# A change to a kernel

A Trainium2 kernel in raw Bass. Each change is traced through the code before it is run; then its result is given, and at the end why.

## The inputs

From the reference program:

~~~python
D_MODEL = 1024
BATCH = 1
SEQ = 512
DEPTH = 1
POOL_WINDOWS = (2, 4, 8, 16)
N_POOL_GROUPS = len(POOL_WINDOWS)
POOL_WIDTH = D_MODEL
POOL_GROUP = POOL_WIDTH // N_POOL_GROUPS
HEAD_DIM = 64
N_Q_HEADS = D_MODEL // HEAD_DIM
N_KV_HEADS = 2
GQA_GROUP = N_Q_HEADS // N_KV_HEADS
WINDOW = 128
BLOCK = 128
ROPE_DIM = HEAD_DIM // 4
ROPE_THETA = 500000.0
Q_WIDTH = N_Q_HEADS * HEAD_DIM
KV_WIDTH = N_KV_HEADS * HEAD_DIM
D_FF = 2816
CONV_WIDTH = 3
EPS = 1e-6
IN_WIDTH = POOL_WIDTH + Q_WIDTH + 2 * KV_WIDTH + 2 * D_MODEL
N_META = 16
GRID_W = 64
DN_HEADS = 4
DN_HEAD_DIM = 128
DN_WIDTH = DN_HEADS * DN_HEAD_DIM
DN_CHUNK = 64
CONV_W = 5
AT_Q_HEADS = 8
AT_KV_HEADS = 2
AT_HEAD_DIM = 64
AT_WIDTH = AT_Q_HEADS * AT_HEAD_DIM
AT_KV_WIDTH = AT_KV_HEADS * AT_HEAD_DIM
Q_BLOCK = 128
ROPE_THETA_2 = 10000.0
ROPE_AXIS_DIM = AT_HEAD_DIM // 2
D_FF_2 = 4 * D_MODEL
MIX_WIDTH = DN_WIDTH + AT_WIDTH
IN_COLS = 4 * DN_WIDTH + 4 * DN_HEADS + AT_WIDTH + 2 * AT_KV_WIDTH
def setup_inputs(seed=0):
    out = dict(first_inputs(seed))
    for name, value in second_inputs(seed + 1).items():
        if name != "x":
            out[name + "_2"] = value
    return out
def setup_inputs(seed=0):
    import zlib
    import numpy as np
    out = dict(_drawn_inputs(seed))
    spreads = {}
    factors = {'q_norm': 8.0,
     'k_norm': 8.0,
     'sinks': 53.69,
     'conv_b': 3.098,
     'dn_out_norm_2': 11.736,
     'q_norm_2': 24.29,
     'k_norm_2': 24.654,
     'norm_mix_pre_2': 2.869,
     'norm_mix_post_2': 4.116,
     'norm_mlp_pre_2': 15.132,
     'norm_mlp_post_2': 57.929}
    for name, (base, spread) in spreads.items():
        noise = np.random.default_rng([zlib.crc32(name.encode()), seed]).standard_normal(out[name].shape)
        drawn = base * np.exp(spread * noise) if base else spread * noise
        out[name] = __import__('jax').numpy.asarray(drawn.astype(out[name].dtype))
    for name, factor in factors.items():
        out[name] = (out[name] * factor).astype(out[name].dtype)
    return out
~~~

## The kernel

This version passes the check below. Parts that the changes do not touch are left out, as marked.

~~~python
from contextlib import ExitStack
import concourse.bass as bass
import numpy as np
from concourse import mybir
P = 128
F32 = mybir.dt.float32
F32R = mybir.dt.float32r
I32 = mybir.dt.int32
ALU = mybir.AluOpType
ACT = mybir.ActivationFunctionType
AX = mybir.AxisListType.X
T = 512
META = 16
L = META + T
HALF = L // 2
D = 1024
KT = D // P
# ... lines 18 to 125 left out
def in_order(meta, real, engine=""):
# ... lines 127 to 129 left out
class Steps:
    def __init__(self, eng, sem, base=0):
        self.eng, self.sem, self.base, self.n = eng, sem, base, 0
    def __call__(self, ins):
        ins.then_inc(self.sem, 1)
        self.n += 1
    def settle(self):
        self.eng.wait_ge(self.sem, self.base + self.n)
def build(nc, w_stream, w_ba, x_t, vec, cst, cst1, cst2, pos, out):
    ctx = ExitStack()
    with ctx:
# ... lines 141 to 144 left out
        ps = ctx.enter_context(nc.psum_tensor("ps", [P, 8, 512], F32))
# ... lines 146 to 155 left out
        ones = sb("ones", [P, P])
        AC = 22080
# ... lines 158 to 204 left out
        n_sq = nrm(2, L)
        n_h = nrm(2, L)
        n_rs = arena[:, AC - 5 * L:AC - 4 * L]
# ... lines 208 to 229 left out
        ar.at = p4
        lane = [{n: ar(4, P) for n in ("EM", "QE", "QD", "AT", "X", "Y", "P")} for _ in range(2)]
        ST = [ar(4, P) for _ in range(2)]
        head_sq = [lane[0][n].rearrange("p a b -> p (a b)") for n in ("EM", "X", "Y", "P")]
        tz = arena[:, ar.at:ar.at + T]
        ar = Area()
        M2 = ar(FT2, T)
        rb = ar(4, T)
        F2 = arena[:, 0:8 * T].rearrange("p (a b) -> p a b", b=T)
        bat = x5[0:16, 1, 0:L]
        wba32 = n_sq.rearrange("p a b -> p (a b)")[:, 0:KT * 16].rearrange("p (a b) -> p a b", b=16)
        wba_hi, wba_lo = (g[:].rearrange("p a b -> p (a b)")[:, 0:KT * P].rearrange("p (a b) -> p a b", b=P) for g in (g_hi, g_lo))
# ... lines 242 to 248 stand in the diff
                 "ba_split ba_done t2_read k2_act k2_side k2_sqrt k2_dve kb2_done kb2_ready v2_turned v2_ready "
                 "dn_act dn_dve dn_c c_act dn_sq dn_ss dn_sqrt dn_ready "
                 "s2_ready mx2_ready e2_ready p2_ready pT2_ready pT2_copied o2_done o2_read "
                 "ba_ready gc_done tab_ready on_sq on_ss on_rs mix_read "
                 "v_loaded c_loaded x_loaded0 x_loaded1 misc_loaded c2_loaded ba_loaded ones_ready out_done fold_ready").split()
        S = {n: sem(n) for n in names}
        dn_pe = [sem(f"dn_pe{i}") for i in range(2)]
        dn_v = [sem(f"dn_v{i}") for i in range(2)]
        dn_a = [sem(f"dn_a{i}") for i in range(2)]
        dn_p = [sem(f"dn_p{i}") for i in range(2)]
        def rounds(u, i=0):
            return u // 4 + i + 1
# ... lines 261 to 264 left out
        def rep(eng, n, body, first=1):
            for i in range(min(first, n)):
                body(i)
            if n > first:
                with eng.Fori(first, n, 1) as i:
# ... lines 270 to 276 left out
        def _(sp):
            sp.dma_start(xT[:, 0:4, :], x_t[:, 0:4, :]).then_inc(S["x_loaded0"], 16)
            def load(i):
# ... lines 280 to 298 left out
            rep(sp, N_FIRST, load)
# ... lines 300 to 302 left out
            with sp.Fori(N_FIRST, N_UNITS // 4, 1) as i:
                load(i)
# ... lines 305 to 309 left out
        def _(pool):
            def split(i):
                for j in range(4):
# ... lines 313 to 317 left out
                    pool.tensor_scalar(w_hi[j][:], raw[j % 2][:], 1.0, 1.0, ALU.mult, ALU.mult).then_inc(S["pool_step"], 1)
                    pool.wait_ge(S["pool_step"], 4 * i + j + 1)
# ... lines 320 to 332 left out
            with pool.Fori(n, N_UNITS // 4, 1) as i:
                split(i)
        @block.scalar
        def _(act):
            step = Steps(act, S["act_step"])
            def a(o, i, f, **kw):
                return nc.scalar.activation(o, i, f, **kw)
            def square(n, f, src, cols):
                wait(act, S["sq_used"], 8 * n + f - 1)
                a(n_sq[:, f % 2, 0:cols], src, ACT.Square).then_inc(S["sq_ready"], 1)
            def inverse_root(src, tmp, dst, scale, bias, done):
                step(a(tmp, src, ACT.Ln, scale=scale, bias=bias))
                step.settle()
# ... lines 346 to 355 stand in the diff
            def high(n, cols):
# ... lines 357 to 362 stand in the diff
            act.wait_ge(S["v_loaded"], 16)
            root(0, ps[:, 7, :], first)
            high(0, REAL)
            act.wait_ge(S["rope_ready"], 2)
            a(rope_s, nrd, ACT.Sin).then_inc(S["rope_ready"], 1)
            a(rope_c, ab, ACT.Sin, scale=-1.0, bias=vcol("half_pi")).then_inc(S["rope_ready"], 1)
            for f in range(8):
                product(act, U_POOLIN + f)
                a(U[:, f, REAL], ps[:, f % 2, :], ACT.Copy).then_inc(S["tile_read"], 1)
            def qk_in(t, n, u, gain):
                product(act, u)
                wait(act, S["qk_side"], t - 1)
                wait(act, S["qk_dve"], t - 1)
# ... lines 376 to 378 left out
                a(qgb[:, t % 2, :], ps[:, n % 2, :], ACT.Copy, scale=gain).then_inc(S["tile_read"], 1)
            def qk_root(t):
                act.wait_ge(S["qk_side"], t + 1)
                inverse_root(ps[:, 2 + t % 2, :], rs[:, t % 2, :], rs[:, t % 2, :], 1.0 / 64, vcol("eps"), S["qk_sqrt"])
            log_set()
            qk_in(0, 8, U_KV, vcol("k_norm"))
            product(act, U_KV + 1)
            a(vT, ps[:, 1, :], ACT.Copy).then_inc(S["tile_read"], 1)
            qk_root(0)
            for t in range(1, 9):
                qk_in(t, 9 + t, U_Q + t - 1, vcol("q_norm"))
                if t == 1:
                    act.wait_ge(S["kb_done"], 1)
                    a(KB, ps[:, 6, :], ACT.Copy).then_inc(S["kb_ready"], 1)
                    act.wait_ge(S["v_turned"], 1)
                    a(vtok.rearrange("p a b -> p (a b)"), ps[:, 7, :], ACT.Copy).then_inc(S["v_ready"], 1)
# ... lines 395 to 397 left out
            def pooled_out(k):
                product(act, U_PM + k)
                for j in range(4):
                    a(U[:, 4 * k + j, REAL], ps[:, 2 + j, :], ACT.Copy, scale=vcol("pool_scale", 4 * k + j)).then_inc(S["pm_read"], 1)
            def gate(i):
                product(act, U_GATE + i)
                if i == 0:
                    act.wait_ge(S["qk_dve"], 9)
                    act.wait_ge(S["v_turned"], 1)
                    act.wait_ge(S["win_ready"], 4)
                if i < 8:
                    a(GA[:, i, :], ps[:, i % 2, :], ACT.Tanh, scale=0.5, bias=vcol("b_gate", 8 + i)).then_inc(S["tile_read"], 1)
                else:
                    wait(act, S["gp_done"], i - 9)
                    a(tg[:, i % 2, :], ps[:, i % 2, :], ACT.Tanh, scale=0.5, bias=vcol("b_gate", i - 8)).then_inc(S["tile_read"], 1)
# ... lines 413 to 421 left out
                    a(s[:, m, :], s[:, m, :], ACT.Exp, bias=small[:, b + m:b + m + 1], accum_out=small[:, b + 8 + m:b + 9 + m])
                a(small[:, b + 12:b + 16], small[:, b + 4:b + 8], ACT.Exp).then_inc(S["exp_ready"], 1)
            def turned(n):
                act.wait_ge(S["pT_ready"], n + 1)
                wait(act, S["pv_done"], n)
                if n >= 4:
                    a(pT[:, 0, :], ps[:, 4, :], ACT.Copy)
                a(pT[:, 1, :], ps[:, 5, :], ACT.Copy).then_inc(S["pT_copied"], 1)
            exps(0)
            exps(1)
            for n in range(16):
                turned(n)
                if n < 14:
# ... lines 435 to 440 stand in the diff
            root(1, ps[:, 7, :], first)
            high(2, REAL)
            def up(i):
                for h in range(2):
                    j = 2 * i + h
                    for e, dst in ((0, cg), (1, cv)):
                        q = 2 * h + e
                        product(act, U_UP + q, i)
                        if isinstance(i, int):
                            wait(act, S["m1_ready"], j - 1)
                        else:
                            act.wait_ge(S["m1_ready"], 2 * i + (h - 1))
                        a(dst[:, h, :], ps[:, q, :], ACT.Identity, scale=V[:, ds(j + VOFF["conv_w"] + 2 * 2 * FT + e * FT)],
# ... lines 454 to 457 left out
            def m_high(src, n0, cnt):
                def body(i):
                    for j in range(4):
                        k = 4 * i + j
                        if isinstance(i, int):
                            wait(act, unit_done[(us + j) % 4], ring_before(us, j, i))
                        else:
                            act.wait_ge(unit_done[(us + j) % 4], ring_before(us, j, i))
                        a(g_hi[:, j, :], src[:, ds(k), :].rearrange("p a b -> p (a b)"), ACT.Copy).then_inc(S["ms_hi"], 1)
                return body
            def ring_before(us, j, i):
                return (us + j) // 4 + i
            us = U_DOWN
            act.wait_ge(S["m1_ready"], FT)
            rep(act, 5, m_high(M1, 0, FT))
            m_tail = m_high(M1, 0, FT)
# ... lines 474 to 479 stand in the diff
            root(2, ps[:, 0:2, 0:HALF], lambda x: x.rearrange("p (a b) -> p a b", a=2))
            high(3, slice(0, L))
            act.wait_ge(S["ba_loaded"], 16)
            act.wait_ge(S["ba_split"], 1)
            a(wba_hi[:, :, 0:16], wba32, ACT.Copy).then_inc(S["ba_split"], 1)
            def two(t, n=0):
                return ps[:, 2 * (t % 2):2 * (t % 2) + 2, 0:HALF]
            def flat(x):
                return x.rearrange("p (a b) -> p a b", a=2)
            def k2_in(t, n, u, gain):
                product(act, u)
                wait(act, S["k2_side"], t - 1)
                if t == 1:
# ... lines 493 to 495 left out
                a(flat(val2[t % 2]), two(n), ACT.Copy, scale=gain).then_inc(S["t2_read"], 1)
# ... lines 497 to 502 left out
            a(flat(x5[:, 1, 0:L]), two(1), ACT.Copy).then_inc(S["t2_read"], 1)
# ... lines 504 to 506 left out
            a(flat(AKB), ps[:, 4:6, 0:HALF], ACT.Copy).then_inc(S["kb2_ready"], 1)
            act.wait_ge(S["v2_turned"], 1)
            a(avtok[:, 0:4, :].rearrange("p a b -> p (a b)"), ps[:, 6, :], ACT.Copy)
            a(avtok[:, 4, :], ps[:, 7, 0:P], ACT.Copy).then_inc(S["v2_ready"], 1)
# ... lines 511 to 513 left out
            act.wait_ge(S["ba_rows"], 1)
            wait(act, S["k2_dve"], 4)
            a(bat.rearrange("p (a b) -> p a b", a=2), ps[0:16, 0:2, 0:HALF], ACT.Copy).then_inc(S["bat_ready"], 1)
# ... lines 517 to 520 left out
            log_set()
# ... lines 522 to 536 left out
            def turned2(n):
                act.wait_ge(S["pT2_ready"], n + 1)
                wait(act, S["o2_done"], n)
                a(ppT[:, 0:4, :].rearrange("p a b -> p (a b)"), ps[:, 6, :], ACT.Copy)
                a(ppT[:, 4, :], ps[:, 7, 0:P], ACT.Copy).then_inc(S["pT2_copied"], 1)
            def dn_copy(d):
                product(act, U_DN2 + d)
                if d >= 12:
                    a(DZ[:, d - 12, 0:HALF - META], two(d)[:, 0, META:HALF], ACT.Copy)
                    a(DZ[:, d - 12, HALF - META:T], two(d)[:, 1, :], ACT.Copy).then_inc(S["t2_read"], 1)
                    return
                wait(act, S["dn_c"], d - 1)
                a(flat(x5[:, d % 2, 2:L + 2]), two(d), ACT.Copy).then_inc(S["t2_read"], 1)
                wait(act, S["dn_c"], d)
                act.wait_ge(S["t2_read"], 6 + d + 1)
                a(y5, x5[:, d % 2, 2:L + 2], ACT.Copy, scale=vcol("dconv", 24 + d)).then_inc(S["c_act"], 1)
# ... lines 553 to 564 left out
            for n in range(32):
                d = n // 2
                turned2(n)
                if n == 25:
                    log_set()
# ... lines 570 to 582 left out
            for f in range(4):
                a(h_hi[:, 4 + f, REAL], AQ[:, f, :], ACT.Copy).then_inc(S["att_hi"], 1)
            if True:
                if True:
                    for st, d, name in in_order(ACT_M, ACT_R, "a"):
# ... lines 588 to 590 left out
                        if name == "E" and d == 0 and st >= 0:
                            act.wait_ge(S["t2_read"], 22)
                            wait(act, S["z_done"], st)
                            a(tz, DZ[:, st, :], ACT.Tanh, scale=0.5).then_inc(S["z_tanh"], 1)
# ... lines 595 to 599 left out
                        elif name[0] == "P":
                            act.wait_ge(dn_pe[d], pe_at(st, name))
                            if st < 0:
                                a(b["P"][r, :, 0:w], ps[r, L0, 0:4 * w].rearrange("p (a b) -> p a b", b=w), ACT.Copy
                                  ).then_inc(dn_a[d], 1)
                            else:
                                a(pair_half(b["P"], int(name[1:]), d),
                                  pair_half(ps[:, L0, :].rearrange("p (a b) -> p a b", b=P), int(name[1:]), d), ACT.Copy
                                  ).then_inc(dn_a[d], 1)
                        elif name == "VN":
                            act.wait_ge(dn_pe[d], pe_at(st, name))
                            a(b["EM"][r, :, :], ps[r, L2, :].rearrange("p (a b) -> p a b", b=P), ACT.Copy).then_inc(dn_a[d], 1)
            log_set()
# ... lines 613 to 616 left out
            def head_high(h):
                act.wait_ge(S["hn_ready"], parts_before(4) + h + 1)
                a(h_hi[:, h, REAL], n_h[:, h % 2, 0:T], ACT.Copy).then_inc(S["hi_ready"], 1)
            for h in range(4):
                act.wait_ge(S["on_ss"], h + 1)
                inverse_root(ps[:, 2 + h, :], head_sq[h], head_sq[h], 1.0 / P, vcol("eps"), S["on_rs"])
                if h:
                    head_high(h - 1)
            head_high(3)
            mixb = F2
            for f in range(KT):
                product(act, U_OUT2 + f)
                if f == 0:
# ... lines 630 to 640 stand in the diff
                    product(act, U_UP2 + q, i)
                    if isinstance(i, int):
                        wait(act, S["m2_ready"], 4 * i + q - 3)
                    else:
                        act.wait_ge(S["m2_ready"], 4 * i + (q - 3))
                    a(rb[:, q, :], ps[:, q, :], ACT.Relu).then_inc(S["relu_ready"], 1)
            rep(act, FT2 // 4, up2)
            us = U_DOWN2
# ... lines 649 to 656 stand in the diff
        def _(pe):
            mm = nc.tensor.matmul
            def unit(u, i, work):
                pe.wait_ge(split_done[u % 4], rounds(u, i))
                last = work(w_hi[u % 4], w_lo[u % 4])
                last.then_inc(unit_done[u % 4], 1)
            def tile(u, i, dst, pieces=(REAL,)):
                def work(hi, lo):
                    for k in range(KT):
                        for n, (w, h) in enumerate(((hi, h_hi), (hi, h_lo), (lo, h_hi))):
                            for p, cols in enumerate(pieces):
                                last = mm(dst[p], w[:, k, :], h[:, k, cols], start=(k == 0 and n == 0),
                                          stop=(k == KT - 1 and n == 2))
                    return last
                unit(u, i, work)
            def tile_pair(u, n, dst, pieces=(REAL,), order=range(KT), ready=None):
                for e in range(2):
                    pe.wait_ge(split_done[(u + e) % 4], rounds(u + e))
                for c, k in enumerate(order):
                    if ready:
                        pe.wait_ge(*ready(k))
                    else:
                        pe.wait_ge(S["h_ready"], parts_before(n) + k + 1)
                    for e in range(2):
                        hi, lo = w_hi[(u + e) % 4], w_lo[(u + e) % 4]
                        for m, (w, h) in enumerate(((hi, h_hi), (hi, h_lo), (lo, h_hi))):
                            for p, cols in enumerate(pieces):
                                last = mm(dst[e][p], w[:, k, :], h[:, k, cols], start=(c == 0 and m == 0),
                                          stop=(c == KT - 1 and m == 2))
                        if c == KT - 1:
                            last.then_inc(unit_done[(u + e) % 4], 1)
            def squares(n, f, dst, cols):
                pe.wait_ge(S["sq_ready"], 8 * n + f + 1)
# ... lines 690 to 695 stand in the diff
                squares(0, f, [ps[:, 7, :]], ALL)
            tile_pair(U_POOLIN, 0, [[ps[:, 0, :]], [ps[:, 1, :]]])
            for f in range(2, 8):
                wait(pe, S["tile_read"], f - 1)
                tile(U_POOLIN + f, 0, [ps[:, f % 2, :]])
            def qk_side(t):
                pe.wait_ge(S["tile_read"], (9 if t == 0 else t + 10))
                wait(pe, S["qk_sqrt"], t - 1)
                wait(pe, S["qk_dve"], t - 1)
                mm(ps[:, 2 + t % 2, :], cst_ap("blk64"), sqb[:, t % 2, :], start=True, stop=True)
                mm(ps[:, 4 + t % 2, :], rot1, qgb[:, t % 2, :], start=True, stop=True).then_inc(S["qk_side"], 1)
            pe.wait_ge(S["tile_read"], 7)
            tile(U_KV, 0, [ps[:, 0, :]])
            pe.wait_ge(S["tile_read"], 8)
# ... lines 710 to 712 left out
            qk_side(0)
            for t in range(1, 9):
                pe.wait_ge(S["tile_read"], t + 8)
                tile(U_Q + t - 1, 0, [ps[:, (9 + t) % 2, :]])
                if t == 1:
                    pe.wait_ge(S["qk_dve"], 1)
                    mm(ps[:, 6, :], cst_ap("swap"), KA, start=True, stop=True).then_inc(S["kb_done"], 1)
                    pe.wait_ge(S["rs_ready"], 1)
                    pe.wait_ge(S["tile_read"], 10)
                    for b in range(NB):
                        last = nc.tensor.transpose(ps[:, 7, b * P:(b + 1) * P], vT[:, b * P:(b + 1) * P], cst_ap("ident"))
                    last.then_inc(S["v_turned"], 1)
                if t > 1:
                    qk_side(t - 1)
            qk_side(8)
            def pooled(k):
                pe.wait_ge(S["win_ready"], 2 * k + 2)
                pe.wait_ge(S["pg_ready"], 2 * k + 2)
                def work(hi, lo):
                    for g in range(2):
                        for f in range(2):
                            for kk in range(2):
                                for n, (w, h) in enumerate(((hi, g_hi), (hi, g_lo), (lo, g_hi))):
                                    last = mm(ps[:, 2 + 2 * g + f, :], w[:, 4 * g + 2 * f + kk, :], h[:, 2 * g + kk, :],
# ... lines 737 to 739 left out
            def gate(i):
                pe.wait_ge(S["tile_read"], 18 + i - 1)
                tile(U_GATE + i, 0, [ps[:, i % 2, :]])
            pe.wait_ge(S["qk_dve"], 9)
# ... lines 744 to 749 left out
            pe.wait_ge(S["kb_ready"], 1)
            pe.wait_ge(S["v_ready"], 1)
            def scores(n):
# ... lines 753 to 757 left out
                for m in range(4):
                    o = 256 * (m % 2) + (0 if blk else P)
                    last = mm(ps[:, 2 + m // 2, o:256 * (m % 2) + 256], Q[r, 4 * g + m, blk * P:(blk + 1) * P], K[r, c],
# ... lines 761 to 771 left out
            def values(n):
# ... lines 773 to 776 left out
                for kb in kbs:
                    last = mm(ps[64 * par:64 * par + 64, 6 + n // 2 % 2, :], vtok[:, blk - 1 + kb, 64 * g:64 * g + 64],
                              pT[:, kb, :], start=(kb == kbs[0]), stop=(kb == 1))
                last.then_inc(S["pv_done"], 1)
            scores(0)
            scores(1)
            for n in range(16):
                turn(n)
                if n < 14:
                    scores(n + 2)
                values(n)
                if n < 14:
                    gate(n + 2)
            pe.wait_ge(S["o_read"], 8)
            pe.wait_ge(S["tile_read"], 34)
            tile_pair(U_OUT, 1, [[ps[:, 0, :]], [ps[:, 1, :]]])
            for f in range(1, KT):
# ... lines 794 to 802 stand in the diff
                        if q == 0:
                            tile_pair(U_UP, 2, [[ps[:, 0, :]], [ps[:, 1, :]]])
                        continue
                    if isinstance(i, int):
                        wait(pe, S["up_read"], 4 * i + q - 3)
                    else:
                        pe.wait_ge(S["up_read"], 4 * i + (q - 3))
                    tile(U_UP + q, i, [ps[:, q, :]])
            pe.wait_ge(S["x_ready"], 8)
            rep(pe, FT // 2, up)
            pe.wait_ge(S["up_read"], 2 * FT)
            def down(us, n0, i, j, start, stop):
                pe.wait_ge(S["ms_ready"], n0 + 4 * i + j + 1)
                def work(hi, lo):
                    for f in range(KT):
                        for n, (w, h) in enumerate(((hi, g_hi), (hi, g_lo), (lo, g_hi))):
                            last = mm(ps[:, f, :], w[:, f, :], h[:, j, :], start=(start and n == 0), stop=(stop and n == 2),
# ... lines 820 to 822 left out
            def down4(us, n0, first, final):
                def body(i):
                    for j in range(4):
                        down(us, n0, i, j, first and isinstance(i, int) and i == 0 and j == 0, final and j == 3)
# ... lines 827 to 831 left out
            for f in range(KT):
                squares(2, f, [ps[:, 0, 0:HALF], ps[:, 1, 0:HALF]], halves)
# ... lines 834 to 839 left out
            def k2_side(t):
# ... lines 841 to 846 left out
                for c in range(2):
                    mm(ps[:, 4 + c, 0:HALF], cst_ap("blk64"), sq2[t % 2][:, halves[c]], start=True, stop=True)
                for c in range(2):
                    last = mm(ps[:, 6 + c, 0:HALF], cst_ap("rot2"), val2[t % 2][:, halves[c]], start=True, stop=True)
# ... lines 851 to 856 left out
            for c in range(2):
                last = mm(ps[:, 4 + c, 0:HALF], cst_ap("swap"), AKA[:, halves[c]], start=True, stop=True)
# ... lines 859 to 869 left out
            for k in range(KT):
                for n, (w, h) in enumerate(((wba_hi, h_hi), (wba_hi, h_lo), (wba_lo, h_hi))):
                    for c in range(2):
                        last = mm(two(0)[c], w[:, k, :], h[:, k, halves[c]], start=(k == 0 and n == 0), stop=(k == KT - 1 and n == 2))
            last.then_inc(S["ba_rows"], 1)
            k2_side(4)
            pe.wait_ge(S["k2_dve"], 5)
            pe.wait_ge(S["bat_ready"], 1)
# ... lines 878 to 881 left out
            def scores2(n):
# ... lines 883 to 887 left out
                for c in range(2):
                    last = mm(ps[:, 4 + c, 0:HALF], AQ[r, h // 2, blk * P:(blk + 1) * P], K[r, halves[c]], start=True, stop=True)
# ... lines 890 to 899 left out
            def values2(n):
# ... lines 901 to 904 left out
                for b in range(5):
                    r = slice(0, P if b < 4 else META)
                    last = mm(o, avtok[r, b, 64 * g:64 * g + 64], ppT[r, b, :], start=(b == 0), stop=(b == 4))
                last.then_inc(S["o2_done"], 1)
            def dn_sum(d):
# ... lines 910 to 913 left out
                for c in range(2):
                    last = mm(two(12 + d // 2)[c], ones[:], (s5, y5)[d % 2][:, halves[c]], start=True, stop=True)
                last.then_inc(S["dn_ss"], 1)
            def wide_half(d, part):
# ... lines 918 to 923 left out
                for k in range(4 * part, 4 * part + 4):
                    for n, (w, h) in enumerate(((w_hi, h_hi), (w_hi, h_lo), (w_lo, h_hi))):
                        for c in range(2):
                            last = mm(two(d)[c], w[u % 4][:, k, :], h[:, k, halves[c]], start=(k == 0 and n == 0),
# ... lines 928 to 935 left out
            for d in range(2):
                h4 = slice(4 * d, 4 * d + 4)
                mm(sums[:, 0:4, h4], cst_ap("upto_b" if d else "upto_f"), G[:, 0:4, h4], start=True, stop=True)
            mm(ps[:, 6, 40:72], ones[:], G[:, 0:4, :], start=True, stop=True)
            mm(sums[:, 4, :], cst_ap("upto_f")[0:META, :], G[0:META, 4, :], start=True, stop=True)
            last = mm(ps[:, 6, 72:80], ones[0:META, :], G[0:META, 4, :], start=True, stop=True)
# ... lines 942 to 958 left out
            if True:
                if True:
                    for st, d, name in in_order(PE_M, PE_R):
# ... lines 962 to 973 left out
                        if name == "A":
                            wait(pe, dn_v[d], dve_at(st - 1, "O") if st > 0 else (dve_at(-1, "O") if st == 0 else 0))
                            for h in range(4):
                                gb = G[r, blk, 4 * d + h:4 * d + h + 1].to_broadcast([w, w])
                                bb = BETA[r, blk, 4 * d + h:4 * d + h + 1].to_broadcast([w, w])
                                mm(hd(L0, h) if meta else L0[:, h * P:(h + 1) * P], gb, U_[r, r], start=True, stop=True)
                                mm(hd(L1, h), bb, cst_ap("ident")[r, r], start=True, stop=True)
                                mm(hd(L2, h), DK[:, h, cols], DK[:, h, cols], start=True, stop=True)
                                last = mm(hd(L3, h), DK[:, h, cols], DQ[:, h, cols], start=True, stop=True)
                        elif name == "T":
                            pe.wait_ge(dn_v[d], dve_at(st, "E"))
                            for h in range(4):
                                if meta:
                                    last = mm(hd(L2, h), b["X"][r, h, r], cst_ap("ident")[r, r], start=True, stop=True)
                                else:
                                    last = nc.tensor.transpose(hd(L2, h), b["X"][:, h, :], cst_ap("ident"))
                        elif name[0] == "P":
# ... lines 991 to 995 left out
                            for h in range(4):
                                last = mm(hd(L0, h), b["EM"][r, h, r], b["X"][r, h, r], start=True, stop=True)
                        elif name[:2] == "XY":
# ... lines 999 to 1001 left out
                            for h in range(4):
                                if not final:
                                    mm(hd(L1, h), b["Y"][r, h, r], b["P"][r, h, r], start=True, stop=True)
                                last = mm(hd(L2, h), b["P"][r, h, r], b["Y"][r, h, r], start=True, stop=True)
# ... lines 1006 to 1011 left out
                        elif name == "KS":
                            for h in range(4):
                                last = mm(L1[:, h * P:(h + 1) * P], DK[:, h, cols], ST[d][:, h, :], start=True, stop=True)
                        elif name == "VN":
                            pe.wait_ge(dn_v[d], dve_at(st, "KV" if meta else "R"))
                            R = b["X"] if meta else b["P"]
                            for h in range(4):
                                last = mm(L2[r, h * P:(h + 1) * P], b["Y"][r, h, r], R[r, h, :], start=True, stop=True)
                        elif name == "OS":
                            pe.wait_ge(dn_a[d], act_at(st, "VN"))
                            for h in range(4):
                                hc = slice(h * P, (h + 1) * P)
                                if not meta:
                                    mm(L3[:, hc], ST[d][:, h, :], b["QE"][:, h, :], start=True, stop=False)
                                    mm(L3[:, hc], b["EM"][:, h, :], b["QD"][:, h, :], start=False, stop=True)
                                last = mm(L0[:, hc], b["AT"][r, h, :], b["EM"][r, h, :], start=True, stop=True)
                        last.then_inc(dn_pe[d], 1)
            for h in range(4):
                pe.wait_ge(S["on_sq"], h + 1)
                mm(ps[:, 2 + h, :], ones[:], head_sq[h], start=True, stop=True).then_inc(S["on_ss"], 1)
            tile_pair(U_OUT2, 4, [[ps[:, 0, :]], [ps[:, 1, :]]], order=(4, 5, 6, 7, 0, 1, 2, 3),
                      ready=lambda k: (S["att_ready"], k - 3) if k >= 4 else (S["h_ready"], parts_before(4) + k + 1))
            for f in range(1, KT):
# ... lines 1035 to 1043 stand in the diff
            def up2(i):
                for q in range(4):
                    if isinstance(i, int) and q < 2:
                        if q == 0:
                            tile_pair(U_UP2, 5, [[ps[:, 0, :]], [ps[:, 1, :]]])
                        continue
                    if isinstance(i, int):
                        wait(pe, S["relu_ready"], 4 * i + q - 3)
                    else:
                        pe.wait_ge(S["relu_ready"], 4 * i + (q - 3))
                    tile(U_UP2 + q, i, [ps[:, q, :]])
            rep(pe, FT2 // 4, up2)
            pe.wait_ge(S["m2_ready"], FT2)
            rep(pe, FT2 // 4 - 1, down4(U_DOWN2, FT, True, False))
            for j in range(4):
                down(U_DOWN2, FT, FT2 // 4 - 1, j, False, j == 3)
            for f in range(KT):
                squares(5, f, [ps[:, 0, :]], ALL)
        @block.vector
        def _(dve):
            v = nc.vector
            step = Steps(dve, S["dve_step"])
            def parts(n, cols, normal, count=KT):
                w = cols.stop - cols.start
                def low(f):
                    dve.wait_ge(S["hi_ready"], parts_before(n) + f + 1)
                    v.tensor_tensor(h_lo[:, f, cols], n_h[:, f % 2, 0:w], h_hi[:, f, cols], ALU.subtract).then_inc(S["h_ready"], 1)
                for f in range(count):
                    if f >= 2:
                        dve.wait_ge(S["h_ready"], parts_before(n) + f - 1)
                    normal(f, n_h[:, f % 2, 0:w])
                    if f:
# ... lines 1076 to 1083 left out
            v.memset(ones[:], 1.0).then_inc(S["ones_ready"], 1)
# ... lines 1085 to 1100 left out
            step(v.tensor_scalar(ab, ab, big, None, ALU.add))
# ... lines 1102 to 1104 left out
            src = ang
            for c, dst in ((6.28125, nrd), (0.0019340515136718750, ang), (1.2556659146e-06, nrd)):
                step(v.scalar_tensor_tensor(out=dst, in0=ab, scalar=-c, in1=src, op0=ALU.mult, op1=ALU.add))
                step.settle()
                src = dst
# ... lines 1110 to 1114 left out
            def windows(g):
                u2 = U[:, 2 * g:2 * g + 2, :]
                dve.wait_ge(S["tile_read"], 2 * g + 2)
                wait(dve, S["win_ready"], g)
                src, d = u2, 1
                for n in range(g + 1):
                    dst = (W0, W1)[n % 2]
                    lo = 2 * d - 1
                    step(v.tensor_tensor(dst[:, :, lo:L], src[:, :, lo:L], src[:, :, lo - d:L - d], ALU.add))
                    step.settle()
                    src, d = dst, 2 * d
                other = W1 if src is W0 else W0
                cnt = cnt16[:, 16 * g:16 * g + 16].unsqueeze(1).to_broadcast([P, 2, 16])
                step(v.tensor_tensor(other[:, :, 0:16], src[:, :, META:META + 16], cnt, ALU.mult))
                step.settle()
                step(v.tensor_tensor(u2[:, :, META:META + 16], other[:, :, 0:16], u2[:, :, META:META + 16], ALU.subtract))
                v.scalar_tensor_tensor(out=u2[:, :, META + 16:L], in0=src[:, :, META + 16:L], scalar=1.0 / d,
# ... lines 1132 to 1141 left out
            def qk(t):
                out_ = KA if t == 0 else Q[:, t - 1, :]
                dve.wait_ge(S["qk_sqrt"], t + 1)
                if t == 0:
                    dve.wait_ge(S["rope_ready"], 4)
                wait(dve, S["qk_dve"], t)
# ... lines 1148 to 1150 left out
                step(v.tensor_tensor(t1, t1, t2, ALU.add))
                step.settle()
                v.tensor_tensor(out_, t1, rs[:, t % 2, :], ALU.mult).then_inc(S["qk_dve"], 1)
# ... lines 1154 to 1172 left out
            def masked_max(n):
# ... lines 1174 to 1179 left out
                v.tensor_tensor(s, ps[:, 2:4, :].rearrange("p a (b c) -> p (a b) c", c=256)[:, :, lo:256], m, ALU.add
# ... lines 1181 to 1189 left out
                v.tensor_tensor(small[:, b + 4:b + 8], small[:, b:b + 4], hs, ALU.add).then_inc(S["mx_ready"], 1)
            def normalise(n):
# ... lines 1192 to 1196 left out
                step(v.tensor_tensor(den, den, small[:, b + 12:b + 16], ALU.add))
# ... lines 1198 to 1201 left out
            def gate_pool(i):
                dve.wait_ge(S["tile_read"], 26 + i + 1)
                dve.wait_ge(S["pm_read"], 8)
                v.scalar_tensor_tensor(out=U[:, i, REAL], in0=tg[:, i % 2, :], scalar=1.0, in1=U[:, i, REAL],
                                       op0=ALU.add, op1=ALU.mult).then_inc(S["gp_done"], 1)
            def attn_out(n):
                blk, g = n // 4, n // 2 % 2
                dve.wait_ge(S["pv_done"], n + 1)
                dve.wait_ge(S["tile_read"], 18 + 4 * g + 4)
                ga = GA[:, 4 * g:4 * g + 4, blk * P:(blk + 1) * P]
                v.scalar_tensor_tensor(out=ga, in0=ga, scalar=1.0, in1=ps[:, 6 + n // 2 % 2, :].rearrange("p (a b) -> p a b", b=P),
                                       op0=ALU.add, op1=ALU.mult).then_inc(S["o_read"], 1)
# ... lines 1214 to 1219 left out
                if n < 15:
                    normalise(n + 1)
                if n == 5:
                    attn_out(3)
                if n % 2 and n != 3:
                    attn_out(n)
                if 7 <= n < 15:
                    gate_pool(n - 7)
            def mixed(f, dst):
                if f == 0:
                    dve.wait_ge(S["gp_done"], 8)
                    dve.wait_ge(S["o_read"], 8)
                    dve.wait_ge(S["tile_read"], 34)
# ... lines 1233 to 1241 stand in the diff
                for h in range(2):
                    j = 2 * i + h
                    for e, dst in ((0, cg), (1, cv)):
                        q = 2 * h + e
                        w = VOFF["conv_w"] + e * FT
                        dve.wait_ge(S["up_act"], 4 * i + q + 1)
                        v.scalar_tensor_tensor(out=dst[:, h, 1:T], in0=ps[:, q, 0:T - 1], scalar=V[:, ds(j + (w + 2 * FT))],
                                               in1=dst[:, h, 1:T], op0=ALU.mult, op1=ALU.add).then_inc(S["dve_up"], 1)
                        dve.wait_ge(S["dve_up"], 4 * i + q + 1)
                        v.scalar_tensor_tensor(out=dst[:, h, 2:T], in0=ps[:, q, 0:T - 2], scalar=V[:, ds(j + w)],
                                               in1=dst[:, h, 2:T], op0=ALU.mult, op1=ALU.add).then_inc(S["up_read"], 1)
                    dve.wait_ge(S["up_read"], 4 * i + 2 * h + 2)
                    dve.wait_ge(S["silu_ready"], 2 * i + h + 1)
# ... lines 1255 to 1257 left out
            def m_low(src, n0, j, i):
                dve.wait_ge(S["ms_hi"], n0 + 4 * i + j + 1)
                v.tensor_tensor(g_lo[:, j, :], src[:, ds(4 * i + j), :].rearrange("p a b -> p (a b)"), g_hi[:, j, :],
                                ALU.subtract).then_inc(S["ms_ready"], 1)
            def low4(src, n0):
                def body(i):
                    for j in range(4):
                        m_low(src, n0, j, i)
# ... lines 1266 to 1271 left out
            for f in range(KT):
                v.tensor_tensor(xT[:, f, REAL], xT[:, f, REAL], ps[:, f, :], ALU.add).then_inc(S["x_ready"], 1)
# ... lines 1274 to 1283 left out
            for t in range(5):
# ... lines 1285 to 1291 left out
                step(v.tensor_tensor(y5, y5, x5[:, 0, 0:L], ALU.add))
# ... lines 1293 to 1303 left out
            step(v.tensor_tensor(tb[1], a_ps, row("dt_bias"), ALU.add))
# ... lines 1305 to 1309 left out
            v.tensor_scalar(tb[3], tb[2], 1.0, None, ALU.add).then_inc(S["ba_ready"], 1)
# ... lines 1311 to 1320 left out
            step(v.tensor_tensor(GCC, GCC, tb[1], ALU.add))
            step.settle()
            dve.wait_ge(S["tab_ready"], 2)
            step(v.tensor_tensor(GCC, GCC, NBE, ALU.add))
# ... lines 1325 to 1327 left out
            step(v.tensor_scalar(BETA, tb[0], 0.5, 0.5, ALU.mult, ALU.add))
# ... lines 1329 to 1352 left out
            def conv(d):
                dve.wait_ge(S["c_act"], 2 * d + 1)
                dve.wait_ge(S["pads_ready"], 1)
                for n, j in enumerate((0, 1, 3, 4)):
                    ins = v.scalar_tensor_tensor(out=y5, in0=x5[:, d % 2, j:j + L], scalar=vcol("dconv", 12 * j + d), in1=y5,
                                                 op0=ALU.mult, op1=ALU.add)
                    if n < 3:
                        step(ins)
                        step.settle()
                    else:
                        ins.then_inc(S["dn_dve"], 1)
            def silu(d):
                dve.wait_ge(S["dn_dve"], d + 1)
                dve.wait_ge(S["c_act"], 2 * d + 2)
                v.scalar_tensor_tensor(out=(DQ, DK, DV)[d // 4][:, d % 4, :], in0=e5, scalar=1.0, in1=y5, op0=ALU.add,
# ... lines 1368 to 1398 left out
            for f in range(4):
                dve.wait_ge(S["att_hi"], f + 1)
                v.tensor_tensor(h_lo[:, 4 + f, REAL], AQ[:, f, :], h_hi[:, 4 + f, REAL], ALU.subtract).then_inc(S["att_ready"], 1)
            if True:
                if True:
                    for st, d, name in in_order(DVE_M, DVE_R, "v"):
# ... lines 1405 to 1423 left out
                        if name == "X" and d == 0 and not meta:
                            dve.wait_ge(S["z_tanh"], st + 1)
                            v.scalar_tensor_tensor(out=DZ[:, st, :], in0=tz, scalar=1.0, in1=DZ[:, st, :], op0=ALU.add,
                                                   op1=ALU.mult).then_inc(S["z_done"], 1)
# ... lines 1428 to 1454 left out
                        elif name[:2] == "XY":
# ... lines 1456 to 1462 left out
                            else:
# ... lines 1464 to 1467 left out
                                last = v.scalar_tensor_tensor(out=y, in0=pair_half(S2, n, 1 - d),
                                                              scalar=cst_ap("rows_b" if d else "rows_f", 1, n), in1=y,
                                                              op0=ALU.mult, op1=ALU.add)
# ... lines 1471 to 1476 left out
                        elif name == "R":
# ... lines 1478 to 1481 left out
                            last = v.tensor_tensor(b["P"], b["P"], b["X"], ALU.add)
                        elif name == "O":
# ... lines 1484 to 1486 left out
                            else:
# ... lines 1488 to 1490 left out
                                else:
                                    step(v.tensor_tensor(o, o, L3, ALU.add))
# ... lines 1493 to 1495 left out
                                last = v.tensor_tensor(ST[d], ST[d], L0, ALU.add)
                        last.then_inc(dn_v[d], 1)
            dve.wait_ge(S["z_done"], 4)
            for f in range(4):
                step(v.scalar_tensor_tensor(out=DZ[:, f, :], in0=OD[:, f, :], scalar=vcol("dn_norm"), in1=DZ[:, f, :],
                                            op0=ALU.mult, op1=ALU.mult))
            step.settle()
            def heads(f, dst):
                dve.wait_ge(S["on_rs"], f + 1)
                v.tensor_tensor(dst, DZ[:, f, :], head_sq[f], ALU.mult).then_inc(S["hn_ready"], 1)
            parts(4, REAL, heads, 4)
            mixb = F2
            def add_normed(src, name, f):
                step(v.scalar_tensor_tensor(out=src[:, f, :], in0=src[:, f, :], scalar=vcol(name, f), in1=n_ri[:, 0:T],
# ... lines 1510 to 1515 stand in the diff
            dve.wait_ge(S["rs_ready"], 5)
            parts(5, REAL, gained("mlp_pre", REAL))
            def up2(i):
                for q in range(4):
                    dve.wait_ge(S["relu_ready"], 4 * i + q + 1)
                    v.tensor_tensor(M2[:, ds(4 * i + q), :].rearrange("p a b -> p (a b)"), rb[:, q, :], rb[:, q, :], ALU.mult
                                    ).then_inc(S["m2_ready"], 1)
# ... lines 1523 to 1528 stand in the diff
def _tiles(w):
    k, n = w.shape
    return w.reshape(k // P, P, n // P, P).transpose(2, 1, 0, 3).reshape(n // P, P, k)
def _cols(v):
    return np.ascontiguousarray(np.asarray(v).reshape(-1, P).T)
def kernel(**inputs):
    import concourse.bacc as _bacc
    from concourse.bass_utils import run_bass_kernel_spmd as _run
    I = {k: np.asarray(v) for k, v in inputs.items()}
    w_in, w_up, w_in2 = I["w_in"][0], I["w_up"][0], I["w_in_2"][0]
    t_in = _tiles(w_in)
    t_up = np.stack([_tiles(w_up[:, :FF]), _tiles(w_up[:, FF:])], 1).reshape(2 * FT, P, D)
    pool = I["w_pool"][0].reshape(2, 2, 2, P, 2, P).transpose(0, 3, 1, 4, 2, 5).reshape(2, P, D)
# ... lines 1542 to 1570 left out
~~~

## The check

Each version is built for the chip and then run in the instruction-level simulator with its race detector on. The run must end, and the outputs must be finite and agree with the reference within bounds. A version can fail by a data race, a semaphore race, a deadlock, NaN or inf, wrong values, a read of memory that it has not written, or a refusal by the build. The simulator fills memory that was never written with NaN and refuses most reads of bytes that still belong to an earlier tile.

## Change 1, to the kernel above

~~~diff
--- before.py
+++ after.py
@@ -242,7 +242,7 @@
         raw_ready = [sem(f"raw_ready{i}") for i in range(2)]
         split_done = [sem(f"split_done{i}") for i in range(4)]
         unit_done = [sem(f"unit_done{i}") for i in range(4)]
-        names = ("z_tanh z_done att_hi att_ready ba_rows bat_ready pool_step act_step dve_step act_up dve_up tile_read qk_side qk_sqrt qk_dve kb_done kb_ready v_turned v_ready "
+        names = ("sum_done z_tanh z_done att_hi att_ready ba_rows bat_ready pool_step act_step dve_step act_up dve_up tile_read qk_side qk_sqrt qk_dve kb_done kb_ready v_turned v_ready "
                  "rope_ready pads_ready win_ready pg_ready pm_read sq_ready sq_used rs_ready hn_ready hi_ready h_ready x_ready "
                  "s_ready s_read mx_ready exp_ready p_ready pT_ready pT_copied pv_done o_read gp_done "
                  "up_act up_read m1_ready silu_ready relu_ready ms_hi ms_ready m2_ready f2_ready "
@@ -346,10 +346,11 @@
                 a(dst, tmp, ACT.Exp, scale=-0.5).then_inc(done, 1)
             def log_set():
                 act.preload_act_table_set("natural_log_exp_and_others")
-            def root(n, src, w, load=True):
-                if load:
-                    log_set()
-                act.wait_ge(S["sq_used"], 8 * (n + 1))
+            def root(n, src, w):
+                if n in (1, 3):
+                    act.wait_ge(S["sum_done"], (n + 1) // 2)
+                else:
+                    act.wait_ge(S["sq_used"], 8 * (n + 1))
                 inverse_root(src, w(n_rs), w(n_ri), 1.0 / D, vcol("eps"), S["rs_ready"])
             def first(x):
                 return x[:, 0:T]
@@ -357,6 +358,7 @@
                 for f in range(KT):
                     act.wait_ge(S["hn_ready"], parts_before(n) + f + 1)
                     a(h_hi[:, f, cols], n_h[:, f % 2, 0:cols.stop - cols.start], ACT.Copy).then_inc(S["hi_ready"], 1)
+            log_set()
             for f in range(KT):
                 act.wait_ge(S["x_loaded0" if f < 4 else "x_loaded1"], 16)
                 square(0, f, xT[:, f, REAL], T)
@@ -435,6 +437,7 @@
                     exps(n + 2)
                     gate(n + 2)
             high(1, REAL)
+            log_set()
             for f in range(KT):
                 act.wait_ge(S["x_ready"], f + 1)
                 square(1, f, xT[:, f, REAL], T)
@@ -474,6 +477,7 @@
             for j in range(2):
                 act.wait_ge(unit_done[(us + j) % 4], ring_before(us, j, 5))
                 a(g_hi[:, j, :], M1[:, 20 + j, :], ACT.Copy).then_inc(S["ms_hi"], 1)
+            log_set()
             for f in range(KT):
                 act.wait_ge(S["x_ready"], 8 + f + 1)
                 square(2, f, xT[:, f, :], L)
@@ -630,11 +634,11 @@
                     act.wait_ge(S["h_ready"], parts_before(5))
                 a(mixb[:, f, :], ps[:, f % 2, :], ACT.Copy)
                 square(3, f, ps[:, f % 2, :], T)
-            root(3, ps[:, 7, :], first, False)
+            root(3, ps[:, 7, :], first)
             for f in range(KT):
                 act.wait_ge(S["x_ready"], 16 + f + 1)
                 square(4, f, xT[:, f, REAL], T)
-            root(4, ps[:, 7, :], first, False)
+            root(4, ps[:, 7, :], first)
             high(5, REAL)
             def up2(i):
                 for q in range(4):
@@ -649,8 +653,8 @@
             act.wait_ge(S["m2_ready"], FT2)
             rep(act, FT2 // 4, m_high(M2, 0, FT2))
             act.wait_ge(unit_done[(U_DOWN2 + 31) % 4], rounds(U_DOWN2 + 31))
-            for f in range(KT):
-                a(F2[:, f, :], ps[:, f, :], ACT.Copy).then_inc(S["f2_ready"], 1)
+            log_set()
+            for f in range(KT):
                 square(5, f, ps[:, f, :], T)
             root(5, ps[:, 0, :], first)
         @block.tensor
@@ -690,6 +694,9 @@
                 for p, c in enumerate(cols):
                     last = mm(dst[p], ones[:], n_sq[:, f % 2, c], start=(f == 0), stop=(f == KT - 1))
                 last.then_inc(S["sq_used"], 1)
+            def sum_all(n):
+                pe.wait_ge(S["sq_used"], 8 * (n + 1))
+                mm(ps[:, 7, :], ones[:], n_rs[:, 0:T], start=True, stop=True).then_inc(S["sum_done"], 1)
             ALL = [slice(0, T)]
             pe.wait_ge(S["ones_ready"], 1)
             for f in range(KT):
@@ -794,9 +801,7 @@
                 if f > 1:
                     pe.wait_ge(S["x_ready"], f - 1)
                     tile(U_OUT + f, 0, [ps[:, f % 2, :]])
-                if f:
-                    squares(1, f - 1, [ps[:, 7, :]], ALL)
-            squares(1, 7, [ps[:, 7, :]], ALL)
+            sum_all(1)
             def up(i):
                 for q in range(4):
                     if isinstance(i, int) and q < 2:
@@ -1035,9 +1040,7 @@
                 if f > 1:
                     wait(pe, S["sq_ready"], 24 + f - 1)
                     tile(U_OUT2 + f, 0, [ps[:, f % 2, :]])
-                if f:
-                    squares(3, f - 1, [ps[:, 7, :]], ALL)
-            squares(3, 7, [ps[:, 7, :]], ALL)
+            sum_all(3)
             pe.wait_ge(S["rs_ready"], 4)
             for f in range(KT):
                 squares(4, f, [ps[:, 7, :]], ALL)
@@ -1233,9 +1236,20 @@
                 v.scalar_tensor_tensor(out=dst, in0=GA[:, f, :], scalar=0.5, in1=U[:, f, REAL], op0=ALU.mult, op1=ALU.add
                                        ).then_inc(S["hn_ready"], 1)
             parts(1, REAL, mixed)
+            def add_squares(n, f):
+                if f == 0:
+                    return
+                dve.wait_ge(S["sq_ready"], 8 * n + f + 1)
+                if f > 1:
+                    dve.wait_ge(S["sq_used"], 8 * n + f)
+                v.tensor_tensor(n_rs[:, 0:T], n_rs[:, 0:T] if f > 1 else n_sq[:, 0, 0:T], n_sq[:, f % 2, 0:T], ALU.add
+                                ).then_inc(S["sq_used"], 2 if f == 1 else 1)
             for f in range(KT):
                 product(dve, U_OUT + f)
                 v.tensor_tensor(xT[:, f, REAL], xT[:, f, REAL], ps[:, f % 2, :], ALU.add).then_inc(S["x_ready"], 1)
+                if f:
+                    add_squares(1, f - 1)
+            add_squares(1, 7)
             dve.wait_ge(S["rs_ready"], 2)
             parts(2, REAL, gained("ffn_norm", REAL))
             def up(i):
@@ -1510,6 +1524,8 @@
                                             op0=ALU.mult, op1=ALU.mult))
                 step.settle()
                 v.tensor_tensor(xT[:, f, REAL], xT[:, f, REAL], src[:, f, :], ALU.add).then_inc(S["x_ready"], 1)
+            for f in range(KT):
+                add_squares(3, f)
             dve.wait_ge(S["rs_ready"], 4)
             for f in range(KT):
                 add_normed(mixb, "mix_post", f)
@@ -1523,6 +1539,10 @@
             rep(dve, FT2 // 4, up2)
             dve.wait_ge(S["m2_ready"], FT2)
             rep(dve, FT2 // 4, low4(M2, FT))
+            for f in range(KT):
+                dve.wait_ge(S["sq_ready"], 40 + f + 1)
+                step(v.tensor_copy(F2[:, f, :], ps[:, f, :]))
+            step.settle()
             dve.wait_ge(S["rs_ready"], 6)
             for f in range(KT):
                 add_normed(F2, "mlp_post", f)
~~~

### Trace

1. The diff, hunk by hunk.
- Names: adds the semaphore `sum_done`.
- `root`: drops `load`. For n = 1 and 3 it waits on `sum_done` at 1 and 2; otherwise on `sq_used` at 8(n+1).
- Scalar: `log_set()` now stands before the square loops of n = 0, 1, 2 and 5. Calls of `root(3)` and `root(4)` lose an argument.
- Scalar tail: the copy of `ps[:, f, :]` into `F2` is removed, with its `f2_ready` increment; only `square(5, f, ...)` remains.
- PE: new `sum_all(n)` reads `n_rs`, writes bank 7, increments `sum_done`. `squares(1, ...)` and `squares(3, ...)` are removed.
- Vector: new `add_squares` sums `n_sq` slots into `n_rs` and increments `sq_used`; it is called for n = 1 and n = 3.
- Vector tail: copies `ps[:, f, :]` to `F2` after `sq_ready` ≥ 40+f+1.

2. `sq_used` for n = 1. PE leaves it at 8 after n = 0. Scalar `square(1, f)` waits for 8+f-1: 7, 8, 9, 10, 11 and so on. Vector skips f = 0. At f = 1 it waits for `sq_ready` ≥ 10, reads slots 0 and 1, and adds 2, giving 10. Square f = 2 (slot 0, wait 9) and f = 3 (slot 1, wait 10) both follow that add. At f = 2 the add makes 11, and square f = 4 waits for 11, so slot 0 is free. At f = 7 the value is 16. No slot is overwritten early.

3. Do the adds see each other's sums? `if f > 1: dve.wait_ge(S["sq_used"], 8 * n + f)` asks for 10 at f = 2 (after the f = 1 add) and 15 at f = 7 (after the f = 6 add). The Vector engine's in-order queue would not make a read-after-write safe, but this semaphore does.

4. Can n = 1 deadlock? At loop trip f Vector has already raised `x_ready` to f+1 before `add_squares(1, f - 1)`. At f = 3 that call waits for `sq_ready` ≥ 11; square(1, 2) needs `x_ready` 3, which is present, and `sq_used` ≥ 9, which is 10. Beside its split weights (`split_done`), PE's tile f needs only `x_ready` ≥ f-1. Progress holds, last trip included.

5. Now `sq_used` has two incrementing engines: can a wait be met by the wrong one? Vector's first increment for n = 1 follows `sq_ready` 10, thus square(1, 1), which waited for 8, all of PE's. PE's first increment for n = 2 follows its own `sum_all(1)` wait for 16. For n = 3 the thresholds are 24 and 32 in the same pattern, and `sum_all(3)` precedes `squares(4, ...)`. These are ordered. The increment of 2 on a compute instruction: the Trainium skill's overview gives 1 for compute semaphores, in a terse list; the printed code does not show a builder rule refusing 2.

6. `n_rs` lifetime. It occupies `arena[:, AC - 5 * L:AC - 4 * L]`, columns 19440 to 19968. Its first write at n = 1 comes after `parts(1, REAL, mixed)` on Vector and after PE's U_OUT products, so the attention data are past their readers. At n = 3 the write follows `sq_ready` 26, hence U_OUT2 products, whose operands needed all head pieces. `mixb = F2` ends at column 4096, so it does not overlap. Scalar's Ln overwrites `n_rs` only after `sum_done`, which follows the PE read. The `F32` arena and `ones` are already a matmul pairing through `head_sq`.

7. Bank 7. `sum_all(1)` writes later than the removed `squares(1, 0, ...)` did, and PE has already passed `o_read` ≥ 8. `sum_all(3)` is likewise later than the accumulation it replaces. Its single matmul has `start=True, stop=True`. Summing the eight squares first and then contracting with ones gives the same total.

8. Removing `squares(3, f - 1)` drops PE's `sq_ready` waits in that loop, but the tiles keep `wait(pe, S["sq_ready"], 24 + f - 1)`. At f = 2 that is 25, after square(3, 0) has read bank 0. For n = 1 the only PSUM reader of banks 0 and 1 there is Vector, covered by `x_ready`.

9. Table loads. Each printed `root` has a preceding `log_set()`: n = 0, 1, 2, 5 from the new calls, n = 3 and 4 from the one before the head loop. Moving them alters timing; the intervening printed calls are Square and Copy.

10. The tail. Scalar runs `square(5, f, ps[:, f, :], T)`, making `sq_ready` 41 at f = 0. Formerly the copy of bank f into `F2` preceded that square on the same engine, so `sq_ready` 41 also stood after the copy of bank 0. Now the copy is Vector's, issued after `dve.wait_ge(S["sq_ready"], 40 + f + 1)`, which is 41 for f = 0.
Who writes bank 0 next? PE: `squares(5, f, [ps[:, 0, :]], ALL)`. At f = 0 it executes `pe.wait_ge(S["sq_ready"], 8 * n + f + 1)`, also 41, then a matmul with `start=True` into `ps[:, 0, :]`.
Question: does anything hold PE until Vector has read bank 0? The body of `squares` has only that wait, followed by the matmuls and the `sq_used` increment. The Vector copies increment only `dve_step` through `step`, and no printed PE wait uses that for this purpose. `sq_used` is raised by PE itself. Nothing orders them.

11. What happens there. When 41 arrives, PE writes bank 0 while Vector starts to read all 512 columns of bank 0, over all 128 partitions. By the Trainium skill's PSUM page, a TensorE write and a VectorE read of one bank and quadrant at once is a collision that returns wrong data; the chip does not arbitrate. Even without overlap, the first feature tile of `F2` could be the sum of squares.

12. Remaining trips. Banks 1 to 7 are not written by PE at the end, and Vector follows Scalar's reading of each through `sq_ready`. `root(5)` reads bank 0 on Scalar after `sq_used` 48; it has no wait on Vector's copy either, a second unordered pairing on bank 0. `step.settle()` orders the `F2` copies before `add_normed`. `F2` overlaying the dead front of the arena is safe, since the last M2 readers precede.

13. Weighing. The summation rewrite for n = 1 and 3 closes under its semaphores. The moved `F2` copy leaves PE's write of bank 0 and Vector's read of bank 0 released by the same value, with no edge between them on any schedule. A race detector should report it; wrong values would be only its consequence. The forecast is a data race on PSUM bank 0 in the final norm.

Verdict before the run: it fails with a data race (chance of passing: 4 in 100).

### Result

The version failed with a data race.

~~~text
PsumBankConflict: PSUM bank conflict (core 0): PE WRITE(ps) and the earlier DVE READ(ps) both use PSUM bank 0, partitions 0-31, and nothing orders them: the earlier instruction is DVE instruction #1066 and engine PE is only synchronized with DVE instructions through #1065.
Prior Instruction I-9883 : DVE TensorCopy wait:S[sq_ready]>=41 out=[dt.float32@arena_set:[[22080, 128], [1, 512]]] in=[dt.float32@ps_set:[[4096, 128], [1, 512]]]  update:S[dve_step]++1
Current Instruction I-7847 :  PE Matmult wait:S[sq_ready]>=41 out=[dt.float32@ps_set:[[4096, 128], [1, 512]]] in=[dt.float32@arena_set+19968:[[22080, 128], [1, 512]], dt.float32@ones_set:[[128, 128], [1, 128]]] start_tensor_calc=True stop_tensor_calc=False tile_size=(128, 128) tile_position=(0, 0)  update:S[sq_used]++1
~~~

## Trying a fix

Step 10 found this fault: DVE #1066 is the bank 0 `tensor_copy` into `F2`, and PE, synchronized through #1065 only, is `squares(5, 0)`; both wait for `sq_ready` 41. PE needs the copy's completion, which the now idle `f2_ready` can carry; that orders `root(5)` too.

~~~diff
--- before.py
+++ after.py
@@ -1061,4 +1061,5 @@
             for j in range(4):
                 down(U_DOWN2, FT, FT2 // 4 - 1, j, False, j == 3)
+            pe.wait_ge(S["f2_ready"], 1)
             for f in range(KT):
                 squares(5, f, [ps[:, 0, :]], ALL)
@@ -1542,6 +1543,6 @@
             for f in range(KT):
                 dve.wait_ge(S["sq_ready"], 40 + f + 1)
-                step(v.tensor_copy(F2[:, f, :], ps[:, f, :]))
-            step.settle()
+                v.tensor_copy(F2[:, f, :], ps[:, f, :]).then_inc(S["f2_ready"], 1)
+            dve.wait_ge(S["f2_ready"], KT)
             dve.wait_ge(S["rs_ready"], 6)
             for f in range(KT):
~~~

PE's first write of bank 0 now follows the completed copy, and `root(5)` follows PE through `sq_used` 48. No cycle arises: the first copy needs only `sq_ready` 41, and `square(5, 2)` is the first Scalar step that needs PE's new `sq_used` 41. Eight increments meet the wait for `KT`, which replaces `settle`. The remaining risk is a left-out use of `f2_ready` or a value error at the end. Chance of passing: 92 in 100.

The patched version passed the check.

The passing run confirms that the bank 0 copy and PE's squares are now ordered without a deadlock; the patched version was not run on a chip. It cures the fault and gives up only the overlap of that copy with PE's first square sum. Keeping the bank 0 copy on Scalar before `square(5, 0, ...)` would mend it too. That left-out lines do not use `f2_ready` was assumed.

## Why change 1 failed

Two engines released by one semaphore value are not ordered with each other by that wait. In the passing kernel Scalar's copy of each bank stood before the `square` that raised `sq_ready`, so PE's wait covered the copy too. On a chip the hazard is real: the Trainium skill's PSUM page says that such a pair is not arbitrated, raises an error and returns wrong data.

The trace in hindsight. Step 10 decided it, by finding that both waits are 41. One small slip, step 9: "the intervening printed calls are Square and Copy". Between each moved `log_set()` and its `root` only Square stands; for n = 3 and 4 the head loop adds Ln and Exp through `inverse_root`. Step 12's second pairing, `root(5)` reading bank 0 with no wait on the copy, is real in the failing version; in the patched version `sq_used` 48 follows `f2_ready`, which orders it. Step 5's doubt about an increment of 2 is settled for build and simulator: the patched version keeps it. Step 6 leans partly on left-out arena lines, and its "after PE's U_OUT products" holds for the first three only: the first write of `n_rs`, `add_squares(1, 1)`, stands in Vector's trip f = 2, with the products of U_OUT + 3 to U_OUT + 7 not yet waited for.

To carry over. When a PSUM read moves to another engine, check every wait that the old engine's increment satisfied: a later access of that bank and quadrant, by any engine other than the new reader, which relied on the old engine's order must now come after the new reader too, through a semaphore or a chain of them.
